# A change to a kernel

A Trainium2 kernel in raw Bass. Each change is traced through the code before it is run; then its result is given, and at the end why.

## The inputs

From the reference program:

~~~python
D_MODEL = 1024
BATCH = 1
SEQ = 256
DEPTH = 2
GRID_W = 64
CTX_LEN = 256
HEAD_DIM = 64
D_CONV = 512
CONV_K = 31
NA_HEADS = 8
NA_MAX_ROWS = 8
NA_COLS = 16
WA_HEADS = 8
WA_KV_HEADS = 2
WA_WINDOW = 128
WA_BLOCK = 128
ROPE_BASE = 10000.0
EPS = 1e-6
D_NA = NA_HEADS * HEAD_DIM
D_WA = WA_HEADS * HEAD_DIM
D_WA_KV = WA_KV_HEADS * HEAD_DIM
SPLIT_SIZES = (2 * D_CONV, D_CONV, D_NA, D_NA, D_NA, D_NA, D_WA, D_WA_KV, D_WA_KV, D_WA, 3 * D_MODEL)
D_IN = sum(SPLIT_SIZES)
SPLIT_POINTS = tuple(int(v) for v in np.cumsum(SPLIT_SIZES)[:-1])
SPLIT_STARTS = (0,) + SPLIT_POINTS
NSA_HEADS = 8
NSA_GROUPS = 2
CMP_BLOCK = 32
CMP_STRIDE = 16
CMP_HIDDEN = 256
SEL_BLOCK = 64
SEL_TOPK = 8
NSA_WINDOW = 512
SWA_HEADS = 8
SWA_GROUPS = 2
SWA_WINDOW = 128
FOX_HEADS = 8
FOX_GATE_BIAS = 3.0
Q_BLOCK = 128
REL_BUCKETS = 32
REL_MAX_DIST = 128
D_FF = 2816
N_BRANCH = 3
LN_EPS = 1e-5
DN_ALPHA = (2 * DEPTH) ** 0.25
DN_BETA = (8 * DEPTH) ** -0.25
W_A = NSA_HEADS * HEAD_DIM
def setup_inputs(seed=0):
    out = dict(first_inputs(seed))
    for name, value in second_inputs(seed + 1).items():
        if name != "x":
            out[name + "_2"] = value
    return out
def setup_inputs(seed=0):
    import zlib
    import numpy as np
    out = dict(_drawn_inputs(seed))
    spreads = {}
    factors = {'ctx': 3.548,
     'norm_g': 8.0,
     'b_ada': 5.718,
     'conv_b': 8.0,
     'cln_g': 8.0,
     'cln_b': 8.0,
     'na_q_norm': 8.0,
     'na_k_norm': 8.0,
     'na_rpb': 8.0,
     'wa_q_norm': 8.0,
     'wa_k_norm': 8.0,
     'wa_sink': 8.0,
     'cmp_pe_k_2': 8.0,
     'cmp_pe_v_2': 7.578,
     'cmp_k_w1_2': 3.358,
     'cmp_k_w2_2': 3.446,
     'swa_sinks_2': 8.0,
     'fox_b_f_2': 64.0,
     'b_gate_2': 64.0}
    for name, (base, spread) in spreads.items():
        noise = np.random.default_rng([zlib.crc32(name.encode()), seed]).standard_normal(out[name].shape)
        drawn = base * np.exp(spread * noise) if base else spread * noise
        out[name] = jnp.asarray(drawn.astype(out[name].dtype))
    for name, factor in factors.items():
        out[name] = (out[name] * factor).astype(out[name].dtype)
    return out
~~~

## The kernel

This version passes the check below. Parts that the changes do not touch are left out, as marked.

~~~python
from contextlib import ExitStack
import numpy as np
import concourse.bass as bass
from concourse import mybir
F32 = mybir.dt.float32
F32R = mybir.dt.float32r
ALU = mybir.AluOpType
ACT = mybir.ActivationFunctionType
AX = mybir.AxisListType
P = 128
D = 1024
KT = D // P
S = 256
DEPTH = 2
DH = 64
HEADS = 8
# ... lines 17 to 22 left out
CB = 16
HALF = CB * P // 2
RING = 4
# ... lines 26 to 46 left out
FFN_UP_CHUNKS = FT
FFN_DOWN_CHUNKS = FT // 2
# ... lines 49 to 77 left out
        self.sem, self.n = sem, 0
def build(nc, wstream, xT, ctxT, cT, consts, vecs, rpb, rel, out):
    ctx = ExitStack()
    with ctx:
        names = {}
        def sb(name, shape, dt=F32, stack=ctx, side="left"):
# ... lines 84 to 86 left out
            return stack.enter_context(nc.sbuf_tensor(name, shape, dt, side=side))
        def count(name):
            return Count(ctx.enter_context(nc.semaphore(name)))
        ring = sb("ring", [P, RING, CB * P])
        w_hi = sb("w_hi", [P, 2, CB * P], F32R)
# ... lines 92 to 101 left out
        def const(name, rows=P):
            a, b = CONSTS[name]
            return cst[0:rows, a:b]
        def par(layer, name):
            a, b = VECS[name]
            return vec[:, layer, a:b]
# ... lines 108 to 113 stand in the diff
        step = count("step")
        read = count("read")
        mixed = count("mixed")
# ... lines 117 to 150 left out
        rows_spread = count("rows_spread")
        values_flat = count("values_flat")
        heads_biased = count("heads_biased")
        piece_done = count("piece_done")
        g0 = [0]
        half_empty = set()
        def load_ahead(sp, n):
# ... lines 158 to 164 stand in the diff
            c = g0[0] + s + 1
            act.wait_ge(landed[c % 2].sem, 16 * (c // 2 + i + 1))
# ... lines 167 to 170 left out
        def round_half(act, c, i, half):
# ... lines 172 to 174 left out
            act.activation(w_hi[:, c % 2, h], ring[:, (c + 2 * i) % RING, h], ACT.Copy).then_inc(hi_done.sem, 1)
        def rest_next(dve, i, s):
            c = g0[0] + s + 1
            for half in range(2):
                rest_half(dve, c, i, half)
        def rest_half(dve, c, i, half):
            h = slice(half * HALF, (half + 1) * HALF)
            dve.wait_ge(hi_done.sem, 2 * c + 1 + half + 4 * i)
# ... lines 183 to 189 stand in the diff
                lead = 0 if g0[0] else 1
                if lead:
# ... lines 192 to 203 left out
            return t[:, bass.ds(j * n, n)]
        def acc(s, n, at=0):
# ... lines 206 to 212 stand in the diff
                pe.wait_ge(acc_free.sem, c - 1 + 2 * i)
        def three(pe, o, w_cols, c, hi, lo, first, last):
            pe.matmul(o, w_hi[:, c, w_cols], hi, start=first, stop=False)
            pe.matmul(o, w_hi[:, c, w_cols], lo, start=False, stop=False)
            return pe.matmul(o, w_lo[:, c, w_cols], hi, start=False, stop=last)
        def pe_columns(pe, i, s, hi, lo, tok, kt=KT, before=None, out=None, half_read=None):
# ... lines 219 to 222 left out
            for m in range(CB // kt):
                for k in range(kt):
                    n = m * kt + k
                    if n % (CB // 2) == 0:
                        pe_half(pe, i, s, 2 * n // CB)
# ... lines 228 to 231 left out
                    if half_read and n == CB // 2 - 1:
                        mm.then_inc(half_read.sem, 1)
# ... lines 234 to 239 stand in the diff
                for m in range(2):
                    mm = three(pe, acc(0, tok, m * 512), slice((m * KT + k) * P, (m * KT + k + 1) * P), g0[0] % 2,
                               hi(k), lo(k), k == 0, k == KT - 1)
            mm.then_inc(chunk_done.sem, 1)
        def pe_in_parts(pe, j, hi, lo, before, out):
            for part in (range(0, 4), range(4, 6), range(6, 8)):
                for m in range(2):
                    for k in part:
                        if k == 0:
                            pe_half(pe, j // 2, j % 2, m)
# ... lines 250 to 284 left out
        def start_stage(c_in):
            with nc.Block() as block:
                @block.sync
                def _(sp):
                    for c in range(RING):
                        if c >= 2:
                            sp.wait_ge(landed[c % 2].sem, 16 * (c // 2))
                        sp.dma_start(ring[:, c, :], wstream[c]).then_inc(landed[c % 2].sem, 16)
                @block.scalar
                def _(act):
                    act.dma_start(c_in[:], cT).then_inc(loaded.sem, 16)
                    act.wait_ge(landed[0].sem, 16)
                    for half in range(2):
                        h = slice(half * HALF, (half + 1) * HALF)
                        act.activation(w_hi[:, 0, h], ring[:, 0, h], ACT.Copy).then_inc(hi_done.sem, 1)
                    act.wait_ge(loaded.sem, 16)
                    act.activation(c_in[:], c_in[:], ACT.Silu).then_inc(step.sem, 1)
                @block.vector
                def _(dve):
                    for half in range(2):
# ... lines 305 to 311 stand in the diff
            upper_half, lower_half = c_both[:, :, 0:2], c_both[:, :, 2:4]
            dve.tensor_copy(upper_half, c_in[:]).then_inc(conditioned.sem, 1)
            dve.wait_ge(conditioned.sem, c0 + 1)
            dve.tensor_tensor(lower_half, c_in[:], upper_half.bitcast(F32), ALU.subtract).then_inc(conditioned.sem, 1)
        def turn_rows(pe, rows, n, at):
            for t in range(n):
                mm = pe.transpose(psum[:, at + 4 * t:at + 4 * t + 4], rows[:, t * P:t * P + P], const("ident")[0:4, 0:4])
            mm.then_inc(rows_turned.sem, 1)
        def modulation(dve, o, b_ada, at, turned_to, m0):
# ... lines 321 to 323 left out
            dve.tensor_tensor(o, v[:, :, 0:2], b_ada.unsqueeze(2).to_broadcast([P, n, 2]), ALU.add
                              ).then_inc(modulated.sem, 1)
            dve.wait_ge(modulated.sem, m0 + 1)
            dve.tensor_tensor(o, v[:, :, 2:4], o, ALU.add).then_inc(modulated.sem, 1)
# ... lines 328 to 332 left out
        def mod_stage(mod, rows, tables):
            r0, lb, t0, m0 = rooted.n, loaded.n, rows_turned.n, modulated.n
            with nc.Block() as block:
                @block.sync
                def _(sp):
                    sp.wait_ge(read.sem, read.n + 2)
                    sp.dma_start(table, tables[2][:]).then_inc(loaded.sem, 16)
                    sp.wait_ge(loaded.sem, lb + 16)
                @block.tensor
                def _(pe):
                    turn_rows(pe, rows, 2 * KT, 0)
                    pe.matmul(psum[0:2 * HEADS, 2048:2048 + 511], tables[0][:], tables[1][:], start=True, stop=True
                              ).then_inc(read.sem, 1)
                @block.scalar
                def _(act):
                    inverse_root(act, psum[:, 1024:1024 + 2 * S], rs[:], eps_col, r0)
                    act.wait_ge(read.sem, read.n + 1)
                    act.activation(tables[2][:], psum[0:2 * HEADS, 2048:2048 + 511], ACT.Copy).then_inc(read.sem, 1)
                @block.vector
                def _(dve):
                    modulation(dve, mod[:, 0:2 * KT, :], par(0, "b_ada")[:, 0:2 * KT], 0, t0 + 1, m0)
                    for source, by, o in (("wa_sink", -1.0, "wa_minus_sink"), ("sinks", -1.0, "minus_sinks"),
                                          ("b_gate", 0.5, "half_b_gate")):
                        dve.tensor_scalar(vec[:, :, slice(*VECS[o])], vec[:, :, slice(*VECS[source])], by,
                                          None, ALU.mult)
                    scales_of(dve, 0, mod, m0 + 2)
# ... lines 359 to 370 left out
                def _(sp):
                    for j in range(n):
                        load_one(sp, j // 2, j % 2)
                        if j == 0:
                            sp.dma_start(x[:, :, 0:S], xT).then_inc(stored.sem, 16)
                        if j == 1:
                            sp.dma_start(x[:, :, S:2 * S], ctxT).then_inc(stored.sem, 16)
                        if j == 2:
                            rel_sb, bucket, _tab = tables
                            sp.dma_start(cst[:, 0:early], consts[:, 0:early]).then_inc(loaded.sem, 16)
                            sp.dma_start(vec[:], vecs).then_inc(loaded.sem, 16)
                            sp.dma_start(rel_sb[:], rel).then_inc(loaded.sem, 16)
                            sp.dma_start(bucket[:], consts[0:32, N_RESIDENT:N_CONST]).then_inc(loaded.sem, 16)
                        if j == 4:
                            sp.dma_start(cst[:, early:], consts[:, early:N_RESIDENT]).then_inc(late_consts.sem, 16)
                @block.tensor
                def _(pe):
                    def sum_squares(k):
                        if k == 0:
                            pe.wait_ge(loaded.sem, loaded.n + 64)
                        pe.wait_ge(squared.sem, q0 + k + 1)
                        pe.matmul(psum[:, 1024:1024 + 2 * S], const("ones_model"), scratch(k), start=k == 0,
                                  stop=k == KT - 1)
                    pe.wait_ge(conditioned.sem, c0 + 2)
                    for j in range(n):
                        pe_acc(pe, j // 2, j % 2)
                        pe_stacked(pe, j // 2, j % 2, acc(j % 2, 256)[0:4], lambda k: c_both[:, k, :], True, True)
                        for k in squares.get(j - 1, ()):
                            sum_squares(k)
                    for k in squares[n - 1]:
                        sum_squares(k)
                @block.scalar
                def _(act):
                    act.preload_act_table_set(LN_AND_EXP)
                    for j in range(n):
                        i, s = j // 2, j % 2
                        round_next(act, i, s)
                        act.wait_ge(chunk_done.sem, g0[0] + s + 1 + 2 * i)
                        act.activation(columns(rows, 2 * i + s, 256), acc(s, 256)[0:4, :], ACT.Copy
                                       ).then_inc(acc_free.sem, 1)
                        if j == 5:
                            act.wait_ge(stored.sem, x_loaded)
                        for k in squares.get(j, ()):
                            act.activation(scratch(k), x[:, k, :], ACT.Square).then_inc(squared.sem, 1)
                @block.vector
                def _(dve):
                    condition(dve, c_both[:])
                    for j in range(n):
                        rest_next(dve, j // 2, j % 2)
# ... lines 420 to 432 left out
        def model_norm(mod, scales, scratch):
            m0, u0, l0, s0 = mixed.n, upper.n, lower.n, scaled_x.n
            def act_steps(act):
                for k in range(KT):
                    act.wait_ge(scaled_x.sem, s0 + k + 1)
# ... lines 438 to 440 left out
                    o.then_inc(mixed.sem, 1)
                round_next(act, 0, 0)
            def pool_steps(pool):
                for k in range(KT):
                    pool.wait_ge(mixed.sem, m0 + k + 1)
# ... lines 446 to 461 left out
        class Moments:
# ... lines 463 to 473 left out
            def add(self, dve, n):
# ... lines 475 to 478 left out
                dve.tensor_tensor(self.total, so_far, x[:, self.order[n], 0:S], ALU.add).then_inc(partial.sem, 1)
# ... lines 480 to 505 left out
            def dve(self, dve, c):
                dve.wait_ge(step.sem, self.b + 1)
                for k in range(KT):
                    dve.tensor_tensor(x[:, k, 0:S], x[:, k, 0:S], self.mean, ALU.subtract).then_inc(centred.sem, 1)
# ... lines 510 to 512 left out
        def layer_norm(layer, which):
            gains, biases = par(layer, f"ln{which}_g"), par(layer, f"ln{which}_b")
            r0, s0, u0, l0 = rooted.n, scaled_x.n, upper.n, lower.n
# ... lines 516 to 518 left out
            def act_steps(act):
                for k in range(KT):
                    act.wait_ge(scaled_x.sem, s0 + k + 1)
# ... lines 522 to 555 left out
        class Attention:
# ... lines 557 to 649 left out
            def dve(self, dve, t):
                v = t - 1
                if t < self.U:
# ... lines 653 to 657 left out
                    if "sink" in u:
                        dve.tensor_copy(self.prob[:, slot, :, n:n + 1], u["sink"].unsqueeze(2)).then_inc(sunk.sem, 1)
# ... lines 660 to 741 left out
        def merge_stage(layer, branches, taps_left, y, sg, prod, op_hi, op_lo, tok, take_out, halves):
# ... lines 743 to 764 left out
            h0, t0, o0, ts0 = half_read.n, rows_turned.n, modulated.n, total_squares.n
# ... lines 766 to 786 left out
            b0, c0, q0, r0, s0, f0 = step.n, centred.n, squared.n, rooted.n, scaled_x.n, affine.n
# ... lines 788 to 806 left out
            def rounds(act, j):
                def half(k, h):
# ... lines 809 to 811 left out
                    else:
                        act.wait_ge(landed[c % 2].sem, 16 * (c // 2 + 1))
                        act.wait_ge(half_read.sem, h0 + seq[k - 1][2] + 1)
# ... lines 815 to 818 left out
            with nc.Block() as block:
                @block.sync
                def _(sp):
                    if not later:
                        load_ahead(sp, n)
                        return
                    for j in range(n):
                        load_one(sp, j // 2, j % 2)
                        if j == own[first + ADA_LATER + 2]:
                            sp.wait_ge(modulated.sem, o0 + 4)
                            sp.dma_start(x[:, :, 0:S], xT).then_inc(stored.sem, 16)
                            sp.dma_start(x[:, :, S:2 * S], ctxT).then_inc(stored.sem, 16)
# ... lines 831 to 892 left out
                def _(act):
# ... lines 894 to 896 left out
                    for j, (kind, b, i) in enumerate(seq):
# ... lines 898 to 914 left out
                        if (kind, i) == ("merge", 0):
                            if b:
                                act.wait_ge(chunk_done.sem, chunk("proj", b - 1, 1) + 1)
                            for h in range(2):
                                m = slice(2 * h, 2 * h + 2)
                                act.wait_ge(mixed.sem, m0 + 2 * b + h + 1)
# ... lines 921 to 951 left out
                        elif k == 10:
                            for k in range(4):
                                act.wait_ge(scaled_x.sem, s0 + k + 1)
# ... lines 955 to 964 left out
                def _(dve):
                    def y_lower(part, m):
                        dve.wait_ge(upper.sem, u0 + 3 * per_branch + part + 1)
                        dve.tensor_tensor(x_lo[:, m, 0:tok], y[:, m, 0:tok], x_hi[:, m, 0:tok].bitcast(F32),
                                          ALU.subtract).then_inc(lower.sem, 1)
                    inner = 0
                    for j, (kind, b, i) in enumerate(seq):
# ... lines 972 to 992 left out
                        if kind == "gate":
# ... lines 994 to 997 left out
                            dve.tensor_tensor(branches[b][:, m, 0:tok], branches[b][:, m, 0:tok], prod[:, m, 0:tok],
                                              ALU.mult).then_inc(mixed.sem, 1)
# ... lines 1000 to 1006 left out
                        if kind == "proj":
# ... lines 1008 to 1011 left out
                            if b:
                                dve.wait_ge(mixed.sem, m0 + 2 * b + 2)
# ... lines 1014 to 1022 left out
                            for piece in range(2 if b else 0):
# ... lines 1024 to 1029 left out
                                dve.tensor_tensor(dest, dest, prod[:, m, 0:tok], ALU.add).then_inc(added.sem, 1)
# ... lines 1031 to 1079 left out
            def _(dve):
                dve.memset(eps_col, EPS)
                dve.memset(ln_eps_col, LN_EPS)
# ... lines 1083 to 1152 left out
                def _(sp):
                    if layer == 0:
                        sp.wait_ge(scaled_x.sem, scaled_x.n)
                    for a in range(2):
                        off = (layer * HEADS * 15 + 5 - a) * 31 + 15 - (GRID_W - 1)
                        sp.dma_start(na_bias[a * GRID_W:(a + 1) * GRID_W, raw:].rearrange("p (h r) -> p h r", h=HEADS),
                                     bass.AP(rpb.tensor, off, [[1, GRID_W], [15 * 31, HEADS], [1, RUN]])
                                     ).then_inc(loaded.sem, 16)
                    load_ahead(sp, n)
# ... lines 1162 to 1202 left out
                def _(pool):
                    norm.pool(pool)
                    for pad in pads:
                        pool.memset(pad[:, :, 0:PAD], 0.0)
                        pool.memset(pad[:, :, PAD + S:], 0.0)
# ... lines 1208 to 1263 left out
        def qkv_stage(layer, tok, conv, nq, nk, nv, wq, wk, wv, tmp, st):
# ... lines 1265 to 1282 left out
            b, r0, w0, n0, t0, s0, f0, c0, d0 = (c.n for c in (
# ... lines 1284 to 1290 left out
            with nc.Block() as block:
                @block.sync
                def _(sp):
                    for j in range(n):
                        load_one(sp, j // 2, j % 2)
                        if j == 6:
                            sp.wait_ge(finished.sem, c0 + 1)
                            for g, once in enumerate((slice(0, DH), slice(DH, P))):
                                for both in (slice(0, DH), slice(DH, P)):
                                    sp.dma_start(wk[both, g, :], wk_once[once, 0, :]).then_inc(doubled.sem, 16)
                    sp.wait_ge(doubled.sem, b0 + 64)
                @block.tensor
                def _(pe):
                    def mean_squares(e):
                        t = plan[e][1]
                        pe.wait_ge(acc_free.sem, g0[0] + e + 1)
                        if e >= 2:
# ... lines 1308 to 1310 left out
                            if e - 2 in turns:
                                pe.wait_ge(sined.sem, s0 + turns.index(e - 2) + 1)
# ... lines 1313 to 1394 left out
                def _(pool):
# ... lines 1396 to 1405 left out
                    def finish(e):
                        m = turns.index(e) + 1
                        pool.wait_ge(cosined.sem, f0 + m)
                        pool.wait_ge(sined.sem, s0 + m)
                        q = plan[e][2][:, :, 0:S]
                        pool.tensor_tensor(q, q, sines[:, 0:tiles[e]], ALU.add).then_inc(finished.sem, 1)
# ... lines 1412 to 1464 left out
                    def _(pe):
                        for t in range(a.length):
                            a.pe(pe, t)
                    @block.vector
                    def _(dve):
                        cuts = [conv.here + (conv.late - conv.here) * t // a.U for t in range(a.U + 1)]
                        for t in range(a.length):
                            a.dve(dve, t)
                            if t < a.U:
                                conv.taps(dve, cuts[t], cuts[t + 1])
                    @block.scalar
                    def _(act):
                        for t in range(a.length):
                            a.act_turned(act, t)
                            a.act_exp(act, t)
# ... lines 1480 to 1483 left out
        class RelBias:
# ... lines 1485 to 1494 left out
            def sync(self, sp):
                for h in (0, HEADS):
                    sp.dma_start(rel_bias[:, h:h + HEADS, :], bass.AP(
                        table.tensor, h * 511, [[1, P], [511, HEADS], [1, 256]])).then_inc(loaded.sem, 16)
            def pe(self, pe, part):
                pe.wait_ge(loaded.sem, self.lb + 32)
                for k in (range(6), range(6, 8))[part]:
                    if part:
                        pe.wait_ge(mixed.sem, self.m0 + k - 5)
                    mm = pe.matmul(self.bank(k), const("flip"), rel_bias[:, 2 * k:2 * k + 2, :], start=True, stop=True)
                mm.then_inc(parted.sem, 1)
            def dve(self, dve, part):
                dve.wait_ge(parted.sem, self.f0 + part + 1)
                for k in (range(6), range(6, 8))[part]:
                    dve.tensor_tensor(rel_bias[:, 2 * k:2 * k + 2, :], self.bank(k).rearrange("p (h k) -> p h k", h=2),
                                      const("causal" if k < 4 else "causal_band").unsqueeze(1).to_broadcast(
                                          [P, 2, 256]), ALU.add).then_inc(mixed.sem, 1)
                if part:
                    dve.wait_ge(mixed.sem, self.m0 + 4)
# ... lines 1514 to 1519 left out
        def ffn_stage(layer, norm, more=True, bias=None):
            lead = 2 if bias else 1
            at = S if bias else 0
            up, down = FFN_UP_CHUNKS, FFN_DOWN_CHUNKS
# ... lines 1524 to 1526 left out
            r0, h0, l0, x0 = read.n, upper.n, lower.n, affine.n
            with ExitStack() as st:
# ... lines 1529 to 1543 left out
                with nc.Block() as block:
                    @block.sync
                    def _(sp):
                        if bias:
                            bias.sync(sp)
                        each_chunk(sp, min(up + down, CHUNKS - RING - g0[0]), lambda i, s: load_one(sp, i, s))
                    @block.tensor
                    def _(pe):
# ... lines 1552 to 1557 left out
                            else:
                                pe_columns(pe, i, s, hi, lo, S)
# ... lines 1560 to 1565 stand in the diff
                                o = psum[:, 512 * m:512 * m + S]
                                for k in range(2):
# ... lines 1568 to 1571 left out
                        def chunk(i, s, start):
                            c = (g0[0] + s) % 2
                            for k in range(2):
                                pe_half(pe, up // 2 + i, s, k)
                                kt = 4 * i + 2 * s + k
                                pe.wait_ge(lower.sem, l0 + 2 * s + k + 1 + 4 * i)
                                for m in order:
                                    if start and k == 0 and m == order[-2]:
                                        pe.wait_ge(acc_free.sem, g0[0] + up)
# ... lines 1581 to 1587 left out
                        pe.wait_ge(acc_free.sem, g0[0] + up - 1)
# ... lines 1589 to 1594 left out
                        moments.pe(pe, (acc_free.sem, g0[0] + up + down))
                    @block.scalar
                    def _(act):
                        if norm:
                            norm.act(act)
                        def chunk(i, s):
                            if not (norm and first(i, s)):
                                round_next(act, i, s)
                            act.wait_ge(chunk_done.sem, g0[0] + s + 1 + 2 * i)
                            act.wait_ge(acc_free.sem, g0[0] + s - 1 + 2 * i)
                            act.activation(gate[:, s, :], acc(s, S), ACT.Silu).then_inc(read.sem, 1)
                        pairs_of(act, chunk)
                        with act.Fori(up // 2, (up + down) // 2) as i:
                            round_next(act, i, 0)
                            round_next(act, i, 1)
                        if more:
                            round_next(act, (up + down) // 2, 0)
                        moments.act(act, g0[0] + up + down + 1)
                    @block.vector
                    def _(dve):
# ... lines 1615 to 1630 left out
                        for n, m in enumerate(order):
                            if n < KT - 1:
                                dve.wait_ge(tile_done.sem, d0 + n + 1)
                            else:
                                dve.wait_ge(chunk_done.sem, g0[0] + up + down)
# ... lines 1636 to 1648 left out
                    def _(pool):
                        def chunk(i, s):
                            j = 2 * i + s
                            pool.wait_ge(acc_free.sem, g0[0] + s + 1 + 2 * i)
                            pool.tensor_copy(h_hi[:, j, :], hid[:, s, :]).then_inc(upper.sem, 1)
                            pool.wait_ge(upper.sem, h0 + s + 1 + 2 * i)
                            pool.tensor_tensor(h_lo[:, j, :], hid[:, s, :], h_hi[:, j, :].bitcast(F32),
                                               ALU.subtract).then_inc(lower.sem, 1)
                        pairs_of(pool, chunk)
# ... lines 1658 to 1663 left out
        def mix_stage(layer):
            with ExitStack() as st:
# ... lines 1666 to 1675 left out
                with ExitStack() as st2:
# ... lines 1677 to 1688 left out
                    fox_bias = [sb("fox_bias", [P, HEADS, P * (qt + 1)], stack=st, side="right") for qt in range(2)]
                    forget = Forget(layer, v_b, fox_bias, st)
# ... lines 1691 to 1715 left out
        def pe_half_columns(pe, j, half, hi, lo, kt, place, middle, before=None):
# ... lines 1717 to 1775 left out
        def stack_lower(dve, o, a, scale):
            low, high = slice(0, DH), slice(DH, P)
            dve.scalar_tensor_tensor(out=o[0][high], in0=a[low], scalar=scale, in1=o[0][low].bitcast(F32),
# ... lines 1779 to 1788 stand in the diff
                act.wait_ge(landed[c % 2].sem, 16 * (c // 2 + 1))
                act.wait_ge(chunk_done.sem, c - 1)
            round_half(act, c, 0, half)
        def attend_and_project(a, forget, plan):
# ... lines 1793 to 1796 left out
            half_empty.add(g0[0] + KEYS)
            low, high = slice(0, DH), slice(DH, P)
            items = woven(a.length, 2 * n, [(e, forget.after(e)) for e in range(forget.PARTS)])
            def result(j):
                return acc(j, 512).rearrange("p (m t) -> p m t", m=2)
            with nc.Block() as block:
                @block.sync
                def _(sp):
                    for j in range(n):
                        load_one(sp, j // 2, j % 2)
                        if j == KEYS + 2:
                            forget.sync(sp)
                        if j == KEYS + 2:
                            sp.wait_ge(upper.sem, u0 + halves.index(KEYS) + 1)
                            sp.wait_ge(copied.sem, c0 + 2)
                            sp.wait_ge(acc_free.sem, g0[0] + KEYS + 1)
                            for part in plan[KEYS][1]:
                                t = part.bitcast(F32)
                                sp.dma_start(t[high, 0, :], t[low, 0, :]).then_inc(doubled.sem, 16)
                                sp.dma_start(t[low, 1, :], t[high, 1, :]).then_inc(doubled.sem, 16)
                    sp.wait_ge(doubled.sem, d0 + 64)
                @block.tensor
                def _(pe):
                    hi, lo = model_operand(S)
                    split = SplitSteps(pe, a)
                    for what, j, half in items:
                        if what == "step":
                            split.step(j)
                        elif what == "extra":
                            forget.pe(pe, j)
                        elif (j, half) != (KEYS, 1):
                            kind, o, _ = plan[j]
                            if kind == "r":
                                mm = pe_half_rows(pe, j, half, o.shape[2], split.rest)
                            else:
                                mm = pe_half_columns(pe, j, half, hi, lo, KT, lambda m: acc(j, S, S * m), split.rest)
                            if half or j == KEYS:
                                mm.then_inc(chunk_done.sem, 1)
                @block.scalar
                def _(act):
# ... lines 1837 to 1851 left out
                    act.preload_act_table_set(LN_AND_EXP)
                    act_woven(act, a, items, forget.act, half_chunk)
# ... lines 1854 to 1860 stand in the diff
                        kind, o, scale = plan[j]
                        if kind == "kk":
                            dve.wait_ge(upper.sem, u0 + halves.index(j) + 1)
                            dve.scalar_tensor_tensor(out=o[1], in0=result(j), scalar=scale, in1=o[0].bitcast(F32),
                                                     op0=ALU.mult, op1=ALU.subtract).then_inc(acc_free.sem, 1)
                        elif kind == "kd":
                            dve.wait_ge(upper.sem, u0 + halves.index(j) + 1)
                            dve.wait_ge(copied.sem, c0 + 1)
                            for g, (r, done) in enumerate(((low, copied), (high, acc_free))):
                                dve.tensor_tensor(o[1][r, g, :], acc(j, S)[r], o[0][r, g, :].bitcast(F32),
                                                  ALU.subtract).then_inc(done.sem, 1)
                    for what, j, half in items:
                        if what == "step":
                            a.dve(dve, j)
# ... lines 1875 to 1884 stand in the diff
            doubled.n += 64
            used(n)
        def attend_and_merge(a, branches, y, sg, prod, bias, moments):
# ... lines 1888 to 1896 left out
            spread = 2 * seq.index(("proj", 2, 0)) - 2
            items = woven(a.length, spread)
            items += [("half", j, h) for j in range(n) for h in range(2) if 2 * j + h >= spread]
# ... lines 1900 to 1903 left out
            with nc.Block() as block:
                @block.sync
                def _(sp):
                    load_ahead(sp, n)
# ... lines 1908 to 1945 left out
                def _(act):
# ... lines 1947 to 1963 left out
                    def half_chunk(j, half):
# ... lines 1965 to 1968 left out
                            act.wait_ge(added.sem, adds(2, 0, 1))
                            y_upper(slice(0, 4))
# ... lines 1971 to 1976 stand in the diff
                        dve.wait_ge(upper.sem, u0 + part + 1)
                        dve.scalar_tensor_tensor(out=x_lo[:, m, 0:S], in0=y[:, m, :], scalar=0.5,
                                                 in1=x_hi[:, m, 0:S].bitcast(F32), op0=ALU.mult, op1=ALU.subtract
                                                 ).then_inc(lower.sem, 1)
                    def take(j):
                        kind, b, i = seq[j]
                        if kind == "out":
                            xs = x[:, 2 * i:2 * i + 2, 0:S]
                            dve.wait_ge(chunk_done.sem, g0[0] + j + 1)
                            dve.scalar_tensor_tensor(out=xs, in0=xs, scalar=DN_ALPHA,
                                                     in1=acc(j, 2048 if i == 0 else 2 * S).rearrange(
                                                         "p (m t) -> p m t", m=2)[:, :, 0:S],
                                                     op0=ALU.mult, op1=ALU.add).then_inc(acc_free.sem, 1)
                            dve.wait_ge(acc_free.sem, g0[0] + j + 1)
                            for tile in range(max(2 * i, 1), 2 * i + 2):
                                moments.add(dve, tile)
# ... lines 1993 to 2000 left out
                    def take_product(j, pieces):
# ... lines 2002 to 2007 left out
                        for piece in pieces:
# ... lines 2009 to 2012 left out
                            dve.scalar_tensor_tensor(
                                out=prod[:, m, :] if b else dest, in0=sg[:, m, :], scalar=1.0,
                                in1=projected(j, piece).rearrange("p (m t) -> p m t", m=2), op0=ALU.add,
                                op1=ALU.mult).then_inc((parted, acc_free)[piece].sem, 1)
                        for piece in pieces if b else ():
# ... lines 2018 to 2023 left out
                            dve.tensor_tensor(dest, dest, prod[:, m, :], ALU.add).then_inc(added.sem, 1)
                    for what, j, half in items:
# ... lines 2026 to 2032 stand in the diff
                            y_lower(0, slice(0, 4))
                        if (j, half) == (last_proj, 1):
# ... lines 2035 to 2037 left out
                    for m in range(2):
                        xs = x[:, KT - 2 + m, 0:S]
                        dve.wait_ge(*((tile_done.sem, tile_done.n + 1), (chunk_done.sem, g0[0] + n))[m])
                        dve.scalar_tensor_tensor(out=xs, in0=xs, scalar=DN_ALPHA, in1=acc(n - 1, S, 512 * m),
                                                 op0=ALU.mult, op1=ALU.add).then_inc((updated, acc_free)[m].sem, 1)
                        if m == 0:
                            dve.wait_ge(updated.sem, updated.n + 1)
                            moments.add(dve, KT - 2)
# ... lines 2046 to 2055 left out
        def project_and_compress(layer, plan, norm, kkc, vc, v_b, gates, st):
# ... lines 2057 to 2068 left out
            c0, d0, s0, f0 = copied.n, doubled.n, stored.n, values_flat.n
# ... lines 2070 to 2090 left out
            with nc.Block() as block:
                @block.sync
                def _(sp):
# ... lines 2094 to 2108 left out
                    sp.wait_ge(stored.sem, s0 + 64)
                @block.gpsimd
                def _(pool):
                    pool.memset(both[:].bitcast(F32), 0.0).then_inc(gpart.sem, 1)
                    earlier = iter([(gpart.sem, gb + 1)] + [(values_flat.sem, f0 + k) for k in range(1, 8)])
                    flatten(pool, range(2, 4), values_flat, lambda: next(earlier))
# ... lines 2115 to 2219 left out
                def _(dve):
                    def lower_flat(w):
                        for g in range(2):
                            dve.wait_ge(hpart.sem, hb + 2 * w + g + 1)
                            dve.tensor_tensor(both[:, w, :, 32 + g * NC_CMP:32 + (g + 1) * NC_CMP],
                                              flat[:, 2 * w + g, :, :],
                                              both[:, w, :, g * NC_CMP:(g + 1) * NC_CMP].bitcast(F32),
                                              ALU.subtract).then_inc(lpart.sem, 1)
# ... lines 2228 to 2230 left out
                    for j in range(n + m + 1):
# ... lines 2232 to 2237 left out
                        if j in halves:
# ... lines 2239 to 2242 left out
                            else:
                                dve.wait_ge(copied.sem, c0 + 2)
                                for r, which, done in ((low, slice(0, 4, 2), copied), (high, slice(1, 4, 2), acc_free)):
                                    dve.tensor_tensor(o[1][r, which], result(j)[r], o[0][r, which].bitcast(F32),
                                                      ALU.subtract).then_inc(done.sem, 1)
# ... lines 2248 to 2250 left out
                    dve.tensor_tensor(kkc[1][:, :, 0:NC_CMP], psum[:, KEYS:KEYS + W].rearrange("p (g c) -> p g c", g=2),
                                      kkc[0][:, :, 0:NC_CMP].bitcast(F32), ALU.subtract).then_inc(step.sem, 1)
# ... lines 2253 to 2265 left out
        class Forget:
# ... lines 2267 to 2269 left out
            def after(part):
                return 2 * part + 1 if part < Forget.FIRST_HEAD else 13 + part
            def __init__(self, layer, v_b, fox_bias, st):
                self.layer, self.v_b, self.fox_bias = layer, v_b, fox_bias
                self.z = sb("z", [P, 2, 3 * 8], stack=st, side="right")
                self.lf = sb("lf", [P, 2, 2 * 8], stack=st, side="right")
# ... lines 2276 to 2285 stand in the diff
            def sync(self, sp):
                sp.wait_ge(step.sem, self.b + 10)
                sp.dma_start(c_table, self.c_rows).then_inc(rows_stored.sem, 16)
                sp.wait_ge(rows_stored.sem, self.w0 + 16)
                for qt in range(2):
                    nk = P * (qt + 1)
                    sp.dma_start(self.fox_bias[qt][:], bass.AP(c_table.tensor, 0, [[0, P], [S, HEADS], [1, nk]])
                                 ).then_inc(rows_spread.sem, 16)
            def dve(self, dve, part):
                b, z, lf = self.b, self.z, self.lf
                zz, neg, ab = z[:, :, 0:8], z[:, :, 8:16], z[:, :, 16:24]
                if part == 0:
                    dve.tensor_tensor(zz, self.v_b[:, :, 152:160], par(self.layer, "b_f").unsqueeze(1).to_broadcast(
                        [P, 2, 8]), ALU.add).then_inc(step.sem, 1)
# ... lines 2300 to 2302 left out
                    dve.scalar_tensor_tensor(out=ab, in0=neg, scalar=2.0, in1=zz, op0=ALU.mult, op1=ALU.subtract
                                             ).then_inc(step.sem, 1)
                if part == 2:
                    dve.wait_ge(step.sem, b + 5)
                    dve.tensor_tensor(lf[:, :, 0:8], neg, ab, ALU.subtract).then_inc(step.sem, 1)
                    dve.tensor_tensor(lf[:, :, 8:16], ab, neg, ALU.subtract).then_inc(step.sem, 1)
                if part == 4:
                    dve.wait_ge(step.sem, b + 8)
                    dve.tensor_copy(self.c_col[:], psum[:, self.SUMS:self.SUMS + 16].rearrange(
                        "p (t h) -> p t h", t=2)).then_inc(step.sem, 1)
                    dve.tensor_copy(self.c_rows, psum[0:HEADS, self.ROWS:self.ROWS + S]).then_inc(step.sem, 1)
                if part == self.FIRST_HEAD:
                    dve.wait_ge(step.sem, b + 9)
# ... lines 2316 to 2336 stand in the diff
                    act.wait_ge(step.sem, self.b + 3)
                    act.activation(ab, ab, ACT.Exp).then_inc(step.sem, 1)
                    act.wait_ge(step.sem, self.b + 4)
                    act.activation(ab, ab, ACT.Ln, bias=1.0).then_inc(step.sem, 1)
            def pe(self, pe, part):
                upto = const("upto")
                if part == 3:
                    pe.wait_ge(step.sem, self.b + 7)
                    at = self.SUMS
                    for qt in range(2):
                        for t in range(qt + 1):
                            mm = pe.matmul(psum[:, at + 8 * qt:at + 8 * qt + 8],
                                           upto[:, t * S + qt * P:t * S + qt * P + P],
                                           self.lf[:, t, 0:8], start=t == 0, stop=t == qt)
# ... lines 2351 to 2404 left out
            def _(dve):
                dve.wait_ge(rooted.sem, rooted.n)
                for k in range(KT):
                    dve.scalar_tensor_tensor(out=x[:, k, 0:S], in0=x[:, k, 0:S], scalar=gains[:, k:k + 1],
                                             in1=rs[:, 0:S], op0=ALU.mult, op1=ALU.mult).then_inc(scaled_x.sem, 1)
            @block.scalar
            def _(act):
                for k in range(KT):
                    act.wait_ge(scaled_x.sem, scaled_x.n + k + 1)
                    act.activation(x[:, k, 0:S], x[:, k, 0:S], ACT.Identity, bias=biases[:, k:k + 1]
                                   ).then_inc(affine.sem, 1)
            @block.sync
            def _(sp):
                for k in range(KT):
                    sp.wait_ge(affine.sem, affine.n + k + 1)
                    sp.dma_start(out[:, k, :], x[:, k, 0:S]).then_inc(stored.sem, 16)
                sp.wait_ge(stored.sem, stored.n + 16 * KT)
# ... lines 2422 to 2596 left out
~~~

## The check

Each version is built for the chip and then run in the instruction-level simulator with its race detector on. The run must end, and the outputs must be finite and agree with the reference within bounds. A version can fail by a data race, a semaphore race, a deadlock, NaN or inf, wrong values, a read of memory that it has not written, or a refusal by the build. The simulator fills memory that was never written with NaN and refuses most reads of bytes that still belong to an earlier tile.

## Change 1, to the kernel above

~~~diff
--- before.py
+++ after.py
@@ -108,6 +108,7 @@
         landed = [count("landed_even"), count("landed_odd")]
         hi_done = count("hi_done")
         split_done = count("split_done")
+        tail_split = count("tail_split")
         chunk_done = count("chunk_done")
         acc_free = count("acc_free")
         loaded = count("loaded")
@@ -158,7 +159,8 @@
             each_chunk(sp, min(n, CHUNKS + 1 - RING - g0[0]), lambda i, s: load_one(sp, i, s))
         def load_one(sp, i, s):
             c = g0[0] + s + RING
-            sp.wait_ge(split_done.sem, 2 * (c - RING + 1) + 4 * i)
+            sp.wait_ge(split_done.sem, c - RING + 1 + 2 * i)
+            sp.wait_ge(tail_split.sem, c - RING + 1 + 2 * i)
             sp.wait_ge(landed[c % 2].sem, 16 * (c // 2 + i))
             sp.dma_start(ring[:, (c + 2 * i) % RING, :], wstream[c + 2 * i]).then_inc(landed[c % 2].sem, 16)
         def round_next(act, i, s):
@@ -183,7 +185,8 @@
             if isinstance(i, int) and half and c + 2 * i in half_empty:
                 h = slice(HALF, HALF + 8)
             dve.tensor_tensor(w_lo[:, c % 2, h], ring[:, (c + 2 * i) % RING, h],
-                              w_hi[:, c % 2, h].bitcast(F32), ALU.subtract).then_inc(split_done.sem, 1)
+                              w_hi[:, c % 2, h].bitcast(F32), ALU.subtract
+                              ).then_inc((split_done, tail_split)[half].sem, 1)
         def each_chunk(eng, n, body):
             pairs = n // 2
             if pairs >= 4:
@@ -206,7 +209,7 @@
             a = 2048 * ((g0[0] + s) % 2) + at
             return psum[:, a:a + n]
         def pe_half(pe, i, s, half):
-            pe.wait_ge(split_done.sem, 2 * (g0[0] + s) + 1 + half + 4 * i)
+            pe.wait_ge((split_done, tail_split)[half].sem, g0[0] + s + 1 + 2 * i)
         def pe_acc(pe, i, s):
             c = g0[0] + s
             if c > 1 or not isinstance(i, int) or i:
@@ -234,6 +237,7 @@
             mm.then_inc(chunk_done.sem, 1)
         def pe_side_by_side(pe, hi, lo, before, tok=S):
             pe_acc(pe, 0, 0)
+            pe_half(pe, 0, 0, 0)
             pe_half(pe, 0, 0, 1)
             for k in range(KT):
                 before(k)
@@ -305,7 +309,7 @@
                         h = slice(half * HALF, (half + 1) * HALF)
                         dve.wait_ge(hi_done.sem, 1 + half)
                         dve.tensor_tensor(w_lo[:, 0, h], ring[:, 0, h], w_hi[:, 0, h].bitcast(F32),
-                                          ALU.subtract).then_inc(split_done.sem, 1)
+                                          ALU.subtract).then_inc((split_done, tail_split)[half].sem, 1)
             step.n, loaded.n = 1, 16
         def condition(dve, c_both):
             c0 = conditioned.n
@@ -1560,6 +1564,7 @@
                         pairs_of(pe, up_chunk, bias and bias.pe)
                         def last_chunk(i, s):
                             c = (g0[0] + s) % 2
+                            pe_half(pe, up // 2 + i, s, 0)
                             pe_half(pe, up // 2 + i, s, 1)
                             pe.wait_ge(lower.sem, l0 + 2 * s + 2 + 4 * i)
                             for m in order:
@@ -1779,10 +1784,13 @@
                                      op0=ALU.mult, op1=ALU.subtract)
             return dve.scalar_tensor_tensor(out=o[1][low], in0=a[high], scalar=scale, in1=o[1][high].bitcast(F32),
                                             op0=ALU.mult, op1=ALU.subtract)
-        def rest_behind(dve, j, half):
+        def rest_behind(dve, j, half, tails):
             q = 2 * j + half - 1
-            if q >= 0:
+            if q >= 0 and not (q % 2 and q // 2 < tails):
                 rest_half(dve, g0[0] + q // 2 + 1, 0, q % 2)
+        def rests_of_tails(pool, tails):
+            for j in range(tails):
+                rest_half(pool, g0[0] + j + 1, 0, 1)
         def round_ahead(act, j, half):
             c = g0[0] + j + 1
             if half == 0:
@@ -1854,7 +1862,7 @@
                     take(n - 1)
                 @block.gpsimd
                 def _(pool):
-                    forget.pool(pool)
+                    rests_of_tails(pool, n)
                 @block.vector
                 def _(dve):
                     def take(j):
@@ -1875,10 +1883,9 @@
                         elif what == "extra":
                             forget.dve(dve, j)
                         else:
-                            rest_behind(dve, j, half)
+                            rest_behind(dve, j, half, n)
                             if j and half == 1:
                                 take(j - 1)
-                    rest_behind(dve, n, 0)
                     take(n - 1)
             upper.n += len(halves)
             copied.n += 2
@@ -1971,6 +1978,9 @@
                         round_ahead(act, j, half)
                     act_woven(act, a, items, None, half_chunk)
                     moments.act(act, g0[0] + n + 1)
+                @block.gpsimd
+                def _(pool):
+                    rests_of_tails(pool, spread // 2)
                 @block.vector
                 def _(dve):
                     def y_lower(part, m):
@@ -2026,7 +2036,7 @@
                         if what == "step":
                             a.dve(dve, j)
                             continue
-                        rest_behind(dve, j, half)
+                        rest_behind(dve, j, half, spread // 2)
                         if j and half == 1 and j != last_proj + 1:
                             take(j - 1)
                         if (j, half) == (last_proj, 0):
@@ -2276,10 +2286,8 @@
                 self.c_col = sb("c_col", [P, 2, 8], stack=st, side="right")
                 self.c_rows = const("cos", HEADS)
                 self.b, self.m0, self.w0, self.s0 = step.n, mixed.n, rows_stored.n, rows_spread.n
-                self.h0 = heads_biased.n
                 step.n += 10
-                mixed.n += HEADS
-                heads_biased.n += 8
+                mixed.n += 2 * HEADS
                 rows_stored.n += 16
                 rows_spread.n += 32
             SUMS, ROWS = 3584, 3840
@@ -2316,21 +2324,11 @@
                     dve.wait_ge(rows_spread.sem, self.s0 + 32)
                 if part >= self.FIRST_HEAD:
                     h = part - self.FIRST_HEAD
-                    o = self.fox_bias[0][:, h, :]
-                    dve.scalar_tensor_tensor(out=o, in0=o, scalar=self.c_col[:, 0, h:h + 1],
-                                             in1=const("causal")[:, P:2 * P], op0=ALU.add, op1=ALU.add
-                                             ).then_inc(mixed.sem, 1)
-            def pool(self, pool):
-                pool.wait_ge(step.sem, self.b + 10)
-                pool.wait_ge(rows_spread.sem, self.s0 + 32)
-                for part in range(4):
-                    h = slice(2 * part, 2 * part + 2)
-                    o = self.fox_bias[1][:, h, :]
-                    pool.tensor_tensor(o, o, self.c_col[:, 1, h].unsqueeze(2).to_broadcast([P, 2, S]), ALU.add
-                                       ).then_inc(heads_biased.sem, 1)
-                    pool.wait_ge(heads_biased.sem, self.h0 + 2 * part + 1)
-                    pool.tensor_tensor(o, o, const("causal").unsqueeze(1).to_broadcast([P, 2, S]), ALU.add
-                                       ).then_inc(heads_biased.sem, 1)
+                    for qt in range(2):
+                        o = self.fox_bias[qt][:, h, :]
+                        dve.scalar_tensor_tensor(out=o, in0=o, scalar=self.c_col[:, qt, h:h + 1],
+                                                 in1=const("causal") if qt else const("causal")[:, P:2 * P],
+                                                 op0=ALU.add, op1=ALU.add).then_inc(mixed.sem, 1)
             def act(self, act, part):
                 ab = self.z[:, :, 16:24]
                 if part == 1:
~~~

### Trace

1. The diff, hunk by hunk.
 - Hunk 1: new semaphore `tail_split`.
 - Hunk 2: `load_one` waits on both split semaphores, each for `c - RING + 1 + 2 * i`.
 - Hunk 3: `rest_half` increments `split_done` for half 0 and `tail_split` for half 1.
 - Hunk 4: `pe_half` waits on the semaphore of its own half.
 - Hunk 5: `pe_side_by_side` waits on both halves.
 - Hunk 6: `start_stage` increments one semaphore per half.
 - Hunk 7: `last_chunk` waits on both halves.
 - Hunk 8: `rest_behind` skips tails below `tails`; `rests_of_tails` runs them on GpSimd.
 - Hunks 9 and 10: in `attend_and_project`, GpSimd does n tails instead of `forget.pool`; DVE drops `rest_behind(dve, n, 0)`.
 - Hunks 11 and 12: in `attend_and_merge`, GpSimd does `spread // 2` tails and DVE the others.
 - Hunks 13 and 14: `Forget` biases both query tiles on DVE; `mixed.n` grows by `2 * HEADS`; `Forget.pool` and its `heads_biased` counts go.

2. Counts of the split semaphores. `start_stage` brings each to 1 for chunk 0, so chunk c brings each to c+1. `pe_half` waits for `g0 + s + 1 + 2i`, which is c+1. `load_one` for chunk c=4 waits for 1 on each: both halves of chunk 0 split. For c=5 it waits for 2. In a loop pair i the value grows by 2. The old total 2(c+1) becomes c+1 on each. This closes.

3. Places that relied on the tail wait covering the head. `pe_side_by_side` and `last_chunk` gain `pe_half(..., 0)`. `pe_in_parts` calls `pe_half(pe, j // 2, j % 2, m)` for m=0 and m=1, which covers both. `pe_columns` calls it at n=0 and n=8. `pe_half_rows` is left out.

4. Coverage in `attend_and_project`. DVE sees q = 2j+half-1. Item (0,0) gives -1, (0,1) gives 0 (head of g0+1), (1,0) gives 1 (tail, skipped), and (n-1,1) gives 2n-2 (head of g0+n). The removed call was q=2n-1, the tail of g0+n. `rests_of_tails` runs j=0..n-1, tails of g0+1..g0+n. Each half is split once. Only GpSimd increments `tail_split` here.

5. Operands of the new GpSimd work: `ring`, `w_hi` and `w_lo`, all SBUF. The Trainium skill bars GpSimd only from PSUM. Each core keeps its own 16 partitions for such an op, so no instruction reads another core's output. `w_hi` comes from ACT and is covered by `hi_done` at 2c+2. This closes.

6. WAR on `w_lo` for a normal chunk c. GpSimd overwrites `w_lo[:, c % 2, h]`, which PE last read in chunk c-2. The `hi_done` value comes after ACT's `act.wait_ge(chunk_done.sem, c - 1)`, so chunks 0..c-2 are complete. This closes.

7. WAR on `w_hi`. ACT rounds chunk c over the bytes that the split of chunk c-2 read. Its printed protection is again `chunk_done >= c-1`. That proves that PE finished chunk c-2, and it proves that the tail split of c-2 finished only if PE waited for that tail. Does PE always do so?

8. No: `elif (j, half) != (KEYS, 1)` skips the second half of chunk `KEYS`, and `if half or j == KEYS` increments `chunk_done` after its first half. Write K = g0+KEYS. PE waits `split_done >= K+1` in chunk K and never `tail_split >= K+1`. Its latest tail wait is chunk K-1's, for K.

9. The tail of K still has a split. `rest_half` narrows it to `slice(HALF, HALF + 8)`, columns 1024:1032, because K is in `half_empty`. With KEYS at least 1, `rests_of_tails` does it on GpSimd, reading `w_hi[:, K % 2, 1024:1032]` and bringing `tail_split` to K+1. The value of KEYS is not printed, but `half_empty.add` comes before rounds of chunks g0+1 and up only, so the entry has a use only if KEYS >= 1.

10. Who overwrites those bytes? ACT, in `round_ahead(act, KEYS+1, 1)`, rounds c=K+2 with `h` = 1024:2048 into `w_hi[:, (K+2) % 2]`, the same slot. At half 0 it waited `chunk_done >= K+1`, met when chunk K's first half completes. The `landed` wait for chunk K+2 leads to a load whose wait is `tail_split >= K-1`. Neither reaches K+1.

11. Can another path order it? `tail_split` is waited on by PE and SP. PE's next tail wait is in item (KEYS+1,1), for K+2. In the printed lines ACT sees that only through `chunk_done >= K+2` at item (KEYS+2,0), after the write. SP's wait for K+1 precedes the load of K+4, also too late. GpSimd has no other increment in this block, since `forget.pool` is gone. In the former code the tail was DVE work, in one queue with `a.dve` and `take`, which could carry the order to ACT. The printed lines show no such link for GpSimd. Three lines of `round_half` are left out; a wait there could close this, though the calls add none. The suspicion stays open: an unordered read by GpSimd and write by ACT.

12. Coverage and handover in `attend_and_merge`. Let T = `spread // 2`. GpSimd does tails g0+1..g0+T and DVE starts at q=2T+1, the tail of g0+T+1, in item (T+1,0). GpSimd's last increment gives g0+T+1. DVE's first waits only `hi_done` 2(g0+T+1)+2, and ACT reached that after `chunk_done >= g0+T`, chunk g0+T-1 complete. That chunk waited `tail_split >= g0+T`, so GpSimd's last increment is not proved.

13. DVE's own earlier `take(T-1)` is for chunk g0+T-1 as well, and `woven(a.length, spread)` puts every attention step before item (T,0). So the DVE increment can meet PE's wait for g0+T+1 in chunk g0+T while GpSimd still writes that tail. The printed lines leave a semaphore race too, in a later stage. Parts of ACT's `half_chunk` are left out.

14. `Forget`. DVE makes 2 increments in each of 8 head parts, 16 = `2 * HEADS`. `c_col` is covered by `step >= b+9` and both spread loads by `rows_spread >= s0+32`. `const("causal")` is 256 wide, as is `fox_bias[1]` per head. The `heads_biased` additions go together with their increments. Other readers of `heads_biased` are not printed.

15. Weighing. The counts are consistent, and no cycle appears: GpSimd waits only on `hi_done`, which ACT raises as before. Two ordering faults remain. The half-empty chunk `KEYS` in `attend_and_project` comes first: GpSimd's 8-column read of `w_hi` against ACT's rounding two chunks later. The handover of `tail_split` in `attend_and_merge` follows, and would be a semaphore race. The forecast is a data race, with the semaphore race as the close second.

Verdict before the run: it fails with a data race (chance of passing: 17 in 100).

### Result

The version failed with a semaphore race.

~~~text
SemaphoreRace: DVE (I-15568) increments semaphore 104:tail_split from 172 to 173 and is not ordered after SP (I-13532)'s wait for it >= 172, which can be met by Pool (I-15313) (incremented it to 172) and also by this update: on hardware the wait may pass after either.
~~~

## Trying a fix

Steps 12 and 13 found this handover. Pool's last `tail_split` increment, 171 to 172, is for chunk 171; DVE's first, to 173, can also meet SP's `load_one` wait for 172. DVE must wait for Pool's last count. Step 11's `w_hi` gap is mended too.

~~~diff
--- before.py
+++ after.py
@@ -1787,4 +1787,6 @@
         def rest_behind(dve, j, half, tails):
             q = 2 * j + half - 1
+            if q == 2 * tails + 1:
+                dve.wait_ge(tail_split.sem, g0[0] + tails + 1)
             if q >= 0 and not (q % 2 and q // 2 < tails):
                 rest_half(dve, g0[0] + q // 2 + 1, 0, q % 2)
@@ -1797,4 +1799,6 @@
                 act.wait_ge(landed[c % 2].sem, 16 * (c // 2 + 1))
                 act.wait_ge(chunk_done.sem, c - 1)
+            if half:
+                act.wait_ge(tail_split.sem, c - 1)
             round_half(act, c, 0, half)
         def attend_and_project(a, forget, plan):
~~~

DVE's first tail increment now comes after every Pool increment, so it is ordered after all that a wait for 172 counts. ACT's new wait proves the split of chunk c-2's tail before its `w_hi` bytes are replaced, including the half-empty chunk. Pool needs only earlier `hi_done` counts, and elsewhere `chunk_done` already implies that split, so no cycle appears. Hidden readers of the `Forget` biases remain the main risk. A pass is likely. Chance of passing: 82 in 100.

The patched version passed the check.

The run confirms that the handover is ordered with both hunks in, and the patched version was not run on a chip. DVE's wait cures the reported fault and keeps the tails on GpSimd. It gives up DVE running ahead of Pool at the handover. No run had DVE's hunk without ACT's, so ACT's is not proven needed. "elsewhere `chunk_done` already implies that split" likely holds, but it partly rests on `pe_half_rows`, which is left out.

## Why change 1 failed

Here, where each increment adds 1, one that a wait does not count is safe only when it is ordered after that wait, or after the increments that the wait counted. The message applies this rule. Before the change DVE alone raised the split count in this block, and the Trainium skill calls the VectorE queue strict FIFO.

A chip could be harmed: chunk 175 is loaded into ring slot 3, chunk 171's slot, while Pool may still read it. That outcome is not run.

The trace in hindsight. Steps 12 and 13 had the real fault, with the right arithmetic. Step 13 named PE's wait; the reported waiter is SP's, in `load_one`, which the step did not try. PE's wait for the same value is likely exposed too, but the message does not name it.

Step 15 went wrong by ranking the half-empty chunk first. Steps 7 to 11 left that suspicion open, yet the forecast was built on it. No run reported that race, and the failing run had already executed `attend_and_project` of layer 0 without ACT's wait. Steps 12 and 13 had two engines raising one counted semaphore with no printed order between them, so that gap deserved at least the same rank.

To carry over. When a counted semaphore's increments are divided between two engines, take every wait on it, those before DMA loads included. Check that each increment which the wait does not count is ordered after the wait, or after the increments that the wait counts. Do not rank such a handover gap below another suspicion that stayed open.
